# A change to a kernel

A Trainium2 kernel in raw Bass. Each change is traced through the code before it is run; then its result is given, and at the end why.

## The inputs

From the reference program:

~~~python
D_MODEL = 1024
BATCH = 1
SEQ = 512
DEPTH = 1
DEC_BATCH = 8
DEC_SEQ = 16
PAST_LEN = 256
CHUNK = 64
Q_BLOCK = 128
EPS = 1e-6
FOX_HEADS = 8
FOX_HEAD_DIM = 64
FOX_WIDTH = FOX_HEADS * FOX_HEAD_DIM
FORGET_BIAS_INIT = 2.0
MLA_HEADS = 8
MLA_NOPE_DIM = 64
MLA_ROPE_DIM = 32
MLA_V_DIM = 64
MLA_Q_LORA = 256
MLA_KV_LORA = 128
MLA_WIDTH = MLA_HEADS * MLA_V_DIM
ROPE_BASE = 10000.0
MIX_WIDTH = FOX_WIDTH + MLA_WIDTH
OFF_FQ = 0
OFF_FK = OFF_FQ + FOX_WIDTH
OFF_FV = OFF_FK + FOX_WIDTH
OFF_FF = OFF_FV + FOX_WIDTH
OFF_CQ = OFF_FF + FOX_HEADS
OFF_CKV = OFF_CQ + MLA_Q_LORA
OFF_KR = OFF_CKV + MLA_KV_LORA
IN_WIDTH = OFF_KR + MLA_ROPE_DIM
PEER_HEADS = 8
PEER_N_KEYS = 128
PEER_EXPERTS = PEER_N_KEYS * PEER_N_KEYS
PEER_KEY_DIM = 256
PEER_HALF = PEER_KEY_DIM // 2
PEER_TOPK = 16
PEER_TOK_BLOCK = 128
kernel_name = "fox_mla_peer_streaming_step"
F32 = jnp.float32
_drawn_inputs = setup_inputs
def setup_inputs(seed: int = 0) -> dict:
    key = jax.random.key(seed)
    ks = jax.random.split(key, 24)
    n = jax.random.normal
    D = D_MODEL
    return {
        "x_prompt": n(ks[0], (BATCH, SEQ, D), F32),
        "x_sample": n(ks[1], (DEC_BATCH, DEC_SEQ, D), F32),
        "cache_fox_k": n(ks[2], (DEPTH, DEC_BATCH, PAST_LEN, FOX_HEADS, FOX_HEAD_DIM), F32),
        "cache_fox_v": n(ks[3], (DEPTH, DEC_BATCH, PAST_LEN, FOX_HEADS, FOX_HEAD_DIM), F32),
        "cache_fox_logf": jax.nn.log_sigmoid(FORGET_BIAS_INIT + n(ks[4], (DEPTH, DEC_BATCH, PAST_LEN, FOX_HEADS), F32)),
        "cache_mla_ckv": n(ks[5], (DEPTH, DEC_BATCH, PAST_LEN, MLA_KV_LORA), F32),
        "cache_mla_krope": n(ks[6], (DEPTH, DEC_BATCH, PAST_LEN, MLA_ROPE_DIM), F32),
        "g_mix": 1.0 + 0.02 * n(ks[7], (DEPTH, D), F32),
        "w_in": n(ks[8], (DEPTH, D, IN_WIDTH), F32) * D ** -0.5,
        "b_f": FORGET_BIAS_INIT + 0.1 * n(ks[9], (DEPTH, FOX_HEADS), F32),
        "g_q": 1.0 + 0.02 * n(ks[10], (DEPTH, MLA_Q_LORA), F32),
        "w_uq": n(ks[11], (DEPTH, MLA_Q_LORA, MLA_HEADS * (MLA_NOPE_DIM + MLA_ROPE_DIM)), F32) * MLA_Q_LORA ** -0.5,
        "g_kv": 1.0 + 0.02 * n(ks[12], (DEPTH, MLA_KV_LORA), F32),
        "w_ukv": n(ks[13], (DEPTH, MLA_KV_LORA, MLA_HEADS * (MLA_NOPE_DIM + MLA_V_DIM)), F32) * MLA_KV_LORA ** -0.5,
        "w_o": n(ks[14], (DEPTH, MIX_WIDTH, D), F32) * MIX_WIDTH ** -0.5,
        "g_ffn": 1.0 + 0.02 * n(ks[15], (DEPTH, D), F32),
        "w_pq": n(ks[16], (DEPTH, D, PEER_HEADS * PEER_KEY_DIM), F32) * D ** -0.5,
        "peer_sub_keys": n(ks[17], (DEPTH, 2, PEER_HEADS, PEER_N_KEYS, PEER_HALF), F32) * PEER_HALF ** -0.5,
        "peer_u": n(ks[18], (DEPTH, PEER_EXPERTS, D), F32) * D ** -0.5,
        "peer_v": n(ks[19], (DEPTH, PEER_EXPERTS, D), F32) * PEER_HEADS ** -0.5,
        "g_final": 1.0 + 0.02 * n(ks[20], (D,), F32),
    }
def setup_inputs(seed=0):
    import zlib
    import numpy as np
    out = dict(_drawn_inputs(seed))
    spreads = {}
    factors = {'g_mix': 2.823, 'g_q': 6.605, 'g_kv': 3.053, 'g_final': 8.645, 'g_ffn': 5.769}
    for name, (base, spread) in spreads.items():
        noise = np.random.default_rng([zlib.crc32(name.encode()), seed]).standard_normal(out[name].shape)
        drawn = base * np.exp(spread * noise) if base else spread * noise
        out[name] = __import__('jax').numpy.asarray(drawn.astype(out[name].dtype))
    for name, factor in factors.items():
        out[name] = (out[name] * factor).astype(out[name].dtype)
    return out
~~~

## The kernel

This version passes the check below. Parts that the changes do not touch are left out, as marked.

~~~python
from contextlib import ExitStack
import numpy as np
import concourse.bass as bass
from concourse import mybir
F32 = mybir.dt.float32
F32R = mybir.dt.float32r
BF16 = mybir.dt.bfloat16
U32 = mybir.dt.uint32
ALU = mybir.AluOpType
ACT = mybir.ActivationFunctionType
AX = mybir.AxisListType
P = 128
D = 1024
KD = D // P
SEQ, DB, DS, PAST = 512, 8, 16, 256
TP = SEQ // P
T = TP + 1
NT = T * P
FH, HD = 8, 64
MH, NOPE, ROPE, VD = 8, 64, 32, 64
QL, KVL = 256, 128
L = PAST + DS
# ... lines 23 to 25 left out
MLA_SCALE = float(NOPE + ROPE) ** -0.5
PH, NK, TK = 8, 128, 16
# ... lines 28 to 31 left out
NEG = -1e30
GROUP = 2
TD = 3
NTD = TD * P
# ... lines 36 to 45 left out
PARTS = 4
PART = CHUNK // PARTS
LAST_ORDER = [*range(TD, T), *range(TD)]
def peer_step_kernel(nc, t_in, t_out):
    base, end = 16512, 229344
    class Region:
        def __init__(self, at):
            self.at = at
        def __call__(self, name, shape, dtype=F32):
# ... lines 55 to 57 left out
            assert self.at <= end, (name, self.at)
            return t
    with ExitStack() as ctx:
        def sem(name):
            return ctx.enter_context(nc.semaphore(name))
        r = Region(base)
        ident = r("ident", [P, P])
# ... lines 65 to 70 stand in the diff
        selh = r("selh", [P, FH, P], BF16)
        selb = r("selb", [P, DB, P])
        cb = r("cb", [P, 3 * P + DS], BF16)
        gm = r("gm", [P, KD])
        bfb = r("bfb", [P, T, FH])
        gq = r("gq", [P, QL])
        gkv = r("gkv", [P, KVL])
        fv = r("fv", [P, T, FH * HD])
        zt_at = r.at
        zT = r("zT", [P, T, 4, P])
        fqT = r("fqT", [P, 4, NT])
        kt_at = r.at
        kT = r("kT", [P, 4, NT])
        ncT = r("ncT", [P, SEQ])
        nc3 = r("nc3", [P, SEQ], BF16)
        nc_mid = r("nc_mid", [P, SEQ], BF16)
        w_uv = r("w_uv", [P, MH * VD])
        wu_at = r.at
        w_uq = r("w_uq", [P, 2, MH, P])
# ... lines 90 to 100 left out
        qps = z("qps", [P, DB, MH, DS])
        qrs = z("qrs", [P, DB, MH, DS])
# ... lines 103 to 113 left out
        assert wv_at + 4 * KD * FH * HD <= wk_at
        sq = Region(a1.at)("sq", [P, KD, NT])
# ... lines 116 to 121 left out
        h_lo = Region(a_at)("h_lo", [P, KD, NT], F32R)
# ... lines 123 to 125 left out
        wq_lo = Region(wq_at)("wq_lo", [P, KD, FH * HD], F32R)
        h_hi2 = [Region(at)(f"h_hi{n}", [P, KD // 2, NT], F32R) for n, at in enumerate((zt_at, kt_at))]
        def h_hi(k):
            return h_hi2[k // (KD // 2)][:, k % (KD // 2)]
        a2 = Region(a_at)
# ... lines 131 to 139 stand in the diff
        vs = s1("vs", [P, 2, 2, FH * HD])
        ckTs = s1("ckTs", [P, 2, L])
        krTs = s1("krTs", [P, 2, L])
        assert s1.at <= zr_at
        s2 = Region(r2_at)
        kTs = s2("kTs", [P, 2, 4, L])
        vn = s2("vn", [P, 2, FH * HD])
        ckr = s2("ckr", [P, 2, 2, KVL])
        ckn = s2("ckn", [P, 2, KVL])
        lfs = s2("lfs", [P, L])
        ncS = s2("ncS", [P, L])
        assert s2.at <= a_at
# ... lines 152 to 175 left out
        hh = hd("hh", [P, KD, NTD], F32R)
# ... lines 177 to 236 left out
        spill = nc.dram_tensor("gate_matrix", [CHUNKS, P, NK, CHUNK], F32, kind="Internal").ap()
        ps = ctx.enter_context(nc.psum_tensor("ps", [P, 8, 512], F32))
# ... lines 239 to 249 left out
        nc_ready, ncs_ready, lfs_loaded = sem("nc_ready"), sem("ncs_ready"), sem("lfs_loaded")
        mq_done, mq_nope, mq_rope = sem("mq_done"), sem("mq_nope"), sem("mq_rope")
        mk_done, mk_copied, kr_copied = sem("mk_done"), sem("mk_copied"), sem("kr_copied")
        qp_done, qs_ready, qbd_ready = sem("qp_done"), sem("qs_ready"), sem("qbd_ready")
        s_done, max_ready, exp_done, p_ready = sem("s_done"), sem("max_ready"), sem("exp_done"), sem("p_ready")
# ... lines 255 to 261 stand in the diff
            sem(n) for n in ("out_done", "x2_ready", "ss2_ready", "rt2_ready", "h2_ready"))
        h2t_done, h2t_copied = sem("h2t_done"), sem("h2t_copied")
        pq_done, pq_copied, sc_done, sc_copied, sc_read = (
            sem(n) for n in ("pq_done", "pq_copied", "sc_done", "sc_copied", "sc_read"))
# ... lines 266 to 283 left out
        dots_done, gelu_done, wts_ready, half_done, acc_done = (
            sem(n) for n in ("dots_done", "gelu_done", "wts_ready", "half_done", "acc_done"))
        ss3_ready, rt4_ready, y_ready, y_stored = (
            sem(n) for n in ("ss3_ready", "rt4_ready", "y_ready", "y_stored"))
# ... lines 288 to 311 stand in the diff
        block = ctx.enter_context(nc.Block())
        @block.sync
        def _(sp):
            ld = sp.dma_start
            ld(ones[:], t_in["ones"]).then_inc(first_loaded, 16)
            ld(gm[:], t_in["gm"]).then_inc(first_loaded, 16)
            for n in range(2):
                k = slice(n * KD // 2, (n + 1) * KD // 2)
                ld(hT[:, k], t_in["xT"][:, k]).then_inc(x_loaded[n], 16)
            ld(wr[:], t_in["wr"]).then_inc(wr_loaded, 16)
            for dst, name in ((ident, "ident"), (c_rope, "c_rope"), (c_rrow, "c_rrow"),
                              (cb, "cb"), (bfb, "bfb"), (gq, "gq"), (gkv, "gkv")):
                ld(dst[:], t_in[name]).then_inc(c_loaded, 16)
            ld(selh[0:96], t_in["selh"]).then_inc(c_loaded, 16)
            ld(selb[0:DB * FH], t_in["selb"]).then_inc(c_loaded, 16)
# ... lines 327 to 330 left out
            sp.wait_ge(meansq, 1)
# ... lines 332 to 335 left out
            rows = lambda name: t_out[name].rearrange("(t p) c -> p t c", p=P)
# ... lines 337 to 341 left out
            ld(rows("krope"), krl[:, :, 64:64 + ROPE]).then_inc(state_stored, 16)
            sp.wait_ge(state_stored, 16 * 5)
            sp.wait_ge(tr_copied, 10)
            ld(lfs[0:64, 0:PAST], t_in["past_logf"]).then_inc(lfs_loaded, 16)
            new_logf = t_out["logf"][SEQ:NT].rearrange("(b q) h -> b h q", b=DB)
            for b in range(DB):
                ld(lfs[b * FH:(b + 1) * FH, PAST:L], new_logf[b], allow_slow_non_contiguous=True).then_inc(lfs_loaded, 16)
            def load_batch(b):
                s = b % 2
                if b == 0:
                    sp.wait_ge(qs_ready, 3)
                    sp.wait_ge(mk_copied, 8)
                if b >= 2:
                    sp.wait_ge(pv_done, batch_read(b - 2))
                q = batch_loaded[s]
                new = slice(SEQ + b * DS, SEQ + (b + 1) * DS)
                ld(kTs[:, s, :, 0:PAST], t_in["past_k"][b]).then_inc(q, 16)
                ld(vs[:, s], t_in["past_v"][b].rearrange("(j p) c -> p j c", p=P)).then_inc(q, 16)
                ld(vn[0:DS, s], t_out["fv"][new]).then_inc(q, 16)
                ld(ckTs[:, s, 0:PAST], t_in["past_ckvT"][b]).then_inc(q, 16)
# ... lines 362 to 371 stand in the diff
            sp.wait_ge(o_copied, 8)
            sp.wait_ge(lat_copied, 1)
            ld(x2[:], t_in["xr"].rearrange("(t p) c -> p t c", p=P)).then_inc(late_loaded, 16)
            ld(gffn[:], t_in["gffn"]).then_inc(late_loaded, 16)
            ld(gfin[:], t_in["gfin"]).then_inc(late_loaded, 16)
            ld(iota[:], t_in["iota"]).then_inc(late_loaded, 16)
            for h in range(PH):
                if h >= 2:
                    sp.wait_ge(pq_done, h - 1)
                ld(wpq[:, h % 2], t_in["wpq"][h]).then_inc(wpq_loaded[h % 2], 16)
                if h == 1:
                    sp.wait_ge(out_done, T)
# ... lines 384 to 387 left out
            sp.wait_ge(eidx_ready, 1)
            load_u(slice(0, 1), 0)
            sp.sem_inc(stage_free, 2)
# ... lines 391 to 399 left out
            with sp.Fori(0, TG) as t:
                with sp.Fori(0, GI) as j:
# ... lines 402 to 407 left out
                    for step in range(STEPS):
                        n, s = i * STEPS + step, step % PER
                        sp.wait_ge(a_done, n + 1)
                        load_u(bass.ds((n + 1) % BLOCKS, 1), (s + 1) % PER)
                        sp.wait_ge(av_done, n + 1)
                        ld(vb[:, s], t_in["peer_v"][bass.ds(n * P, P), :]).then_inc(vb_loaded[s], 16)
            sp.wait_ge(ub_loaded[0], 16 * (BLOCKS // PER + 1))
            for u, t in enumerate(LAST_ORDER):
                sp.wait_ge(y_ready, u + 1)
                ld(t_out["y"][t * P:(t + 1) * P], yout[:, t]).then_inc(y_stored, 16)
            sp.wait_ge(y_stored, 16 * T)
        @block.gpsimd
        def _(pool):
            links = [0]
            def link(ins):
                links[0] += 1
                ins.then_inc(pool_chain, 1)
                pool.wait_ge(pool_chain, links[0])
            pool.wait_ge(tr_copied, 5)
            pool.wait_ge(proj_done, 23)
            for h in range(MH):
# ... lines 429 to 440 stand in the diff
                s = b % 2
                new = slice(b * DS, (b + 1) * DS)
                if b == 0:
                    pool.wait_ge(state_stored, 16 * 5)
                    pool.wait_ge(qs_ready, 3)
                    pool.wait_ge(mk_copied, 8)
                    pool.wait_ge(tr_copied, 10)
                if b >= 2:
                    pool.wait_ge(pv_done, batch_read(b - 2))
                for i, (dst, src) in enumerate(((kTs[:, s, :, PAST:L], kT[:, :, SEQ + b * DS:SEQ + (b + 1) * DS]),
                                                (ckTs[:, s, PAST:L], zT[:, TP, 2, new]),
                                                (krTs[64:96, s, PAST:L], zT[64:96, TP, 3, new]))):
                    nc.gpsimd.tensor_copy(dst, src).then_inc(new_keys, 1)
                    pool.wait_ge(new_keys, 3 * b + i + 1)
# ... lines 455 to 460 left out
            def decode(pair, parts):
# ... lines 462 to 467 left out
                for c, oh, dst in parts:
# ... lines 469 to 475 left out
                    for s in range(2):
                        ins = nc.gpsimd.tensor_tensor(dst[:, :, bass.ds((pair * 2 + s) * TK, TK)],
# ... lines 478 to 507 left out
        def _(act):
            links = [0]
            A = nc.scalar.activation
            def link(ins):
                links[0] += 1
                ins.then_inc(act_chain, 1)
                act.wait_ge(act_chain, links[0])
# ... lines 515 to 557 left out
            for u in range(10):
                act.wait_ge(tr_done, u + 1)
                bank = ps[:, 6 + u % 2].rearrange("p (c k) -> p c k", c=4)
# ... lines 561 to 564 left out
            for h in range(MH):
                b = 3 * (h % 2)
                act.wait_ge(mq_done, h + 1)
                A(qmT[0:NOPE, h, 0:SEQ], ps[0:NOPE, b], ACT.Copy, scale=MLA_SCALE)
                A(qmT[0:NOPE, h, SEQ:NT], ps[0:NOPE, b + 2, 0:P], ACT.Copy, scale=MLA_SCALE).then_inc(mq_nope, 1)
            for u in range(12):
                act.wait_ge(mk_done, u + 1)
                bank = ps[:, u % 4]
                if u < 8:
                    A(kmT[0:NOPE, u], bank[0:NOPE], ACT.Copy).then_inc(mk_copied, 1)
                else:
                    A(vm[:, u - 8], bank, ACT.Copy).then_inc(mk_copied, 1)
            for g in range(2):
# ... lines 578 to 580 left out
                A(qps[:, :, 4 * g:4 * g + 4, :].rearrange("p b h q -> p h b q"),
                  ps[:, 4 + g].rearrange("p (h b q) -> p h b q", h=4, b=DB), ACT.Copy).then_inc(qs_ready, 1)
            act.wait_ge(mq_rope, MH)
            A(qrs[64:96].rearrange("p b h q -> p h b q"),
# ... lines 585 to 606 stand in the diff
                if n_ >= 2:
                    copy_transposed(n_ - 2)
            for t in range(T):
                act.wait_ge(ss2_ready, t + 1)
                A(small[:, 45 + t:46 + t], small[:, 40 + t:41 + t], ACT.Sqrt, scale=1.0 / D,
                  bias=eps_col[:, 0:1]).then_inc(rt2_ready, 1)
                if t == T - 1:
                    act.wait_ge(h2t_copied, 2 * t)
                    A(hh[:], h2T[:, :, 0:NTD], ACT.Copy).then_inc(hh_ready, 1)
                for g in range(2):
                    act.wait_ge(h2t_done, 2 * t + g + 1)
                    A(h2T[:, 4 * g:4 * g + 4, t * P:(t + 1) * P],
                      ps[:, 4 + g].rearrange("p (c k) -> p c k", c=4), ACT.Copy).then_inc(h2t_copied, 1)
            def copy_queries(h):
# ... lines 621 to 624 left out
                A(pq[:, s, :, 0:SEQ], ps[:, 0:2, :], ACT.Copy)
# ... lines 626 to 645 left out
            def scale_two(quarter):
                act.wait_ge(asel_ones, quarter + 1)
                for k in range(PART - 2, PART):
                    tok = quarter * PART + k
                    ins = A(asel[:, quarter % PARTS, k], asel[:, quarter % PARTS, k], ACT.Copy, scale=gT[:, tok:tok + 1])
# ... lines 651 to 668 left out
            with act.Fori(0, TG) as t:
                with act.Fori(0, GI) as j:
                    i = t * GI + j
                    for step in range(STEPS):
# ... lines 673 to 676 left out
                        A(vh[:, s % 2], vb[:, s], ACT.Copy).then_inc(vh_ready, 1)
                        act.wait_ge(ub_loaded[nxt], 16 * turn + (32 if nxt == 0 else 16))
                        act.wait_ge(a_done, n + 3)
                        A(uh[:, nxt % 2], ub[:, nxt], ACT.Copy).then_inc(uh_ready, 1)
# ... lines 681 to 685 left out
                        A(acth[:, s % 2], actv[:, s % 2], ACT.Copy).then_inc(acth_ready, 1)
            for u, t in enumerate(LAST_ORDER[:TG]):
                act.wait_ge(ss3_ready, u + 1)
                A(small[:, 45 + t:46 + t], small[:, 40 + t:41 + t], ACT.Sqrt, scale=1.0 / D,
                  bias=eps_col[:, 0:1]).then_inc(rt4_ready, 1)
            for t in range(TD):
                act.wait_ge(dense_done, t + 1)
                link(A(yout[:, t], ps[:, 2 * t:2 * t + 2].rearrange("p a b -> p (a b)"), ACT.Square,
                       accum_out=small[:, 40 + t:41 + t]))
                A(small[:, 45 + t:46 + t], small[:, 40 + t:41 + t], ACT.Sqrt, scale=1.0 / D,
                  bias=eps_col[:, 0:1]).then_inc(rt4_ready, 1)
# ... lines 697 to 703 stand in the diff
                mm(ps[:, 0, :], ones[:], sq[:, k, 0:SEQ], start=(k == 0), stop=(k == KD - 1))
                last = mm(ps[:, 1, 0:P], ones[:], sq[:, k, SEQ:NT], start=(k == 0), stop=(k == KD - 1))
            last.then_inc(meansq, 1)
            for n in range(23):
                if n >= 4:
                    pe.wait_ge(proj_copied, n - 3)
                bank = ps[:, 2 + n % 4]
                if n in (0, 5, 10, 15):
                    pe.wait_ge(w_split, n // 5 + 1)
                for k in range(KD):
                    if n == 0:
                        pe.wait_ge(h_split, k + 1)
                    if n < 15:
                        rows = slice(n % 5 * P, (n % 5 + 1) * P)
                        w_hi, w_lo = ((wr_hi, wr_lo), (wk_hi, wk_lo), (wv_hi, wv_lo))[n // 5]
                        out = bank[:, 0:w_hi.shape[2]]
                        a_hi, a_lo, b_hi, b_lo = h_hi(k)[:, rows], h_lo[:, k, rows], w_hi[:, k, :], w_lo[:, k, :]
                    else:
                        c, part = divmod(n - 15, 2)
# ... lines 723 to 727 left out
                    last = mm(out, a_lo, b_hi, start=False, stop=(k == KD - 1))
                last.then_inc(proj_done, 1)
            pe.wait_ge(c_loaded, 16 * 9)
            for u in range(10):
# ... lines 732 to 738 left out
                for c in range(4):
                    last = tr(ps[:, 6 + u % 2, c * P:(c + 1) * P], src[c], ident[:])
# ... lines 741 to 744 left out
            for h in range(MH):
# ... lines 746 to 749 left out
                for k in range(2):
                    on = dict(start=(k == 0), stop=(k == 1))
                    mm(ps[0:96, b, :], w_uq[:, k, h, 0:96], zT[:, 0:TP, k, :], **on)
                    mm(ps[64:96, b + 1, :], w_uq[:, k, h, 96:P], zT[:, 0:TP, k, :], **on)
                for k in range(2):
                    mm(ps[0:96, b + 2, 0:P], w_uq[:, k, h, 0:96], zT[:, TP, k, :], start=(k == 0), stop=(k == 1))
                for k in range(2):
                    last = mm(ps[64:96, b + 2, P:2 * P], w_uq[:, k, h, 96:P], zT[:, TP, k, :],
                              start=(k == 0), stop=(k == 1))
                last.then_inc(mq_done, 1)
            pe.wait_ge(mq_nope, MH)
            pe.wait_ge(mq_rope, MH)
            for u in range(12):
                if u >= 4:
                    pe.wait_ge(mk_copied, u - 3)
                if u < 8:
                    mm(ps[0:NOPE, u % 4], w_uk[:, u], zT[:, 0:TP, 2, :], start=True, stop=True).then_inc(mk_done, 1)
                else:
                    mm(ps[:, u % 4], zT[:, u - 8, 2, :], w_uv[:], start=True, stop=True).then_inc(mk_done, 1)
            for h in range(MH):
                last = mm(ps[:, 4 + h // 4, (h % 4) * P:(h % 4 + 1) * P], w_ukT[0:NOPE, h], qmT[0:NOPE, h, SEQ:NT],
                          start=True, stop=True)
# ... lines 772 to 855 stand in the diff
                    scores(n)
                if 2 <= n < ALL + 2:
# ... lines 858 to 864 stand in the diff
            last.then_inc(up_done, 1)
            def project_out(t):
                if t == 0:
                    pe.wait_ge(wo_loaded, 16)
                    pe.wait_ge(o_copied, 8)
# ... lines 870 to 872 left out
                for j in range(2):
                    for c in range(8):
                        last = mm(ps[:, 2 * (t % 2) + j], oT[:, c, t * P:(t + 1) * P], w_o[:, c, j * 512:(j + 1) * 512],
                                  start=(c == 0), stop=(c == 7))
                last.then_inc(out_done, 1)
            def transpose_h2(t):
                pe.wait_ge(h2_ready, t + 1)
                for g in range(2):
                    if t >= 1:
                        pe.wait_ge(h2t_copied, 2 * (t - 1) + g + 1)
                    for c in range(4):
                        k = 4 * g + c
                        last = tr(ps[:, 4 + g, c * P:(c + 1) * P], h2[:, t, k * P:(k + 1) * P], ident[:])
# ... lines 886 to 896 left out
            def sample_queries(h):
                if h == 0:
                    pe.wait_ge(h2t_copied, 2 * T)
                for c in range(2):
                    for k in range(KD):
                        last = mm(ps[:, 2, c * P:(c + 1) * P], wpq[:, h % 2, k, c * P:(c + 1) * P], h2T[:, k, SEQ:NT],
# ... lines 903 to 992 left out
        def _(dve):
            V = nc.vector
            links = [0]
            def link(ins):
                links[0] += 1
                ins.then_inc(dve_chain, 1)
                dve.wait_ge(dve_chain, links[0])
# ... lines 1000 to 1018 left out
            for t in range(T):
                for q, (off, width) in enumerate(((R_CQ, QL), (R_CKV, KVL))):
                    a = zr[:, t, off:off + width]
                    ins = V.tensor_tensor_reduce(out=(cqn, ckvn)[q][:, t], in0=a, in1=a, scale=1.0, scalar=0.0, op0=ALU.mult,
# ... lines 1023 to 1050 left out
            lf = prob[0:FH, 0, :]
            link(V.tensor_scalar(lf.rearrange("p (t k) -> p t k", t=TP), zT[0:FH, 0:TP, 3, :], -1.0, None, ALU.mult))
            link(V.memset(prob[0:64, 1, :], 1.0))
            link(V.tensor_tensor_scan(ncT[0:FH], prob[0:FH, 1, :], lf, 0.0, ALU.mult, ALU.add))
            rest = prob[0:FH, 0, :]
            link(V.tensor_copy(nc3[0:FH], ncT[0:FH]))
            link(V.tensor_tensor(rest, ncT[0:FH], nc3[0:FH], ALU.subtract))
            link(V.tensor_copy(nc_mid[0:FH], rest))
            V.tensor_copy(nc3[32:32 + FH], nc_mid[0:FH])
            link(V.tensor_tensor(rest, rest, nc_mid[0:FH], ALU.subtract))
            V.tensor_copy(nc3[64:64 + FH], rest).then_inc(nc_ready, 1)
            rr = slice(64, 96)
            for h in range(MH):
                b = 3 * (h % 2)
                dve.wait_ge(mq_done, h + 1)
# ... lines 1066 to 1108 stand in the diff
                if 1 <= n_ <= ALL:
                    normalise(n_ - 1)
                if n_ >= 4:
                    copy_out(n_ - 4)
            dve.wait_ge(up_done, 1)
            V.tensor_copy(oT[:, 4:8, SEQ:NT], ps[:, 7].rearrange("p (c k) -> p c k", c=4)).then_inc(lat_copied, 1)
            dve.wait_ge(late_loaded, 64)
            for t in range(T):
                dve.wait_ge(out_done, t + 1)
                V.tensor_tensor(x2[:, t], x2[:, t], ps[:, 2 * (t % 2):2 * (t % 2) + 2].rearrange("p a b -> p (a b)"),
                                ALU.add).then_inc(x2_ready, 1)
                dve.wait_ge(x2_ready, t + 1)
                V.tensor_tensor_reduce(out=h2[:, t], in0=x2[:, t], in1=x2[:, t], scale=1.0, scalar=0.0, op0=ALU.mult,
                                       op1=ALU.add, accum_out=small[:, 40 + t:41 + t]).then_inc(ss2_ready, 1)
                dve.wait_ge(rt2_ready, t + 1)
                link(V.reciprocal(small[:, 45 + t:46 + t], small[:, 45 + t:46 + t]))
                V.scalar_tensor_tensor(out=h2[:, t], in0=x2[:, t], scalar=small[:, 45 + t:46 + t], in1=gffn[:],
                                       op0=ALU.mult, op1=ALU.mult).then_inc(h2_ready, 1)
            dve.wait_ge(hh_ready, 1)
            V.tensor_tensor(hl[:], h2T[:, :, 0:NTD], hh[:].bitcast(F32), ALU.subtract).then_inc(hl_ready, 1)
# ... lines 1129 to 1131 left out
            def head_pair(pair):
                q = [0]
                def step(ins):
# ... lines 1135 to 1138 left out
                def top16(src, rest, val, idx, read=None):
                    for a, v in zip(src, val):
                        ins = V.max(v[:, 0:8], a)
                    step(ins)
                    for a, r_, v, i_ in zip(src, rest, val, idx):
                        V.max_index(i_[:, 0:8], v[:, 0:8], a)
                        ins = V.match_replace(r_, v[:, 0:8], a, NEG)
# ... lines 1146 to 1148 left out
                    for r_, v in zip(rest, val):
                        ins = V.max(v[:, 8:16], r_)
                    step(ins)
                    for r_, v, i_ in zip(rest, val, idx):
                        ins = V.max_index(i_[:, 8:16], v[:, 8:16], r_)
# ... lines 1154 to 1302 left out
    c_rope = np.stack([cos.T[j % 16], sin.T[j % 16] * sign], 1) * np.float32(MLA_SCALE)
    c_rrow = np.stack([cos, sin]).reshape(2, T, P, 16).transpose(2, 0, 1, 3)
    selh = np.zeros((3, 32, FH, P), mybir.dt.np(BF16))
    selh[:, np.arange(FH), np.arange(FH)] = 1
    selb = np.zeros((DB, FH, DB, FH, DS), np.float32)
# ... lines 1308 to 1311 left out
    fmask = np.where(k <= q, 0, NEG)
    mmask = np.where(k // 64 <= q // 64, 0, NEG)
    nmask = np.where(np.arange(DS)[None] <= q % DS, 0, NEG)
    cb = np.concatenate([np.eye(P), fmask, mmask, nmask], 1).astype(mybir.dt.np(BF16))
# ... lines 1316 to 1351 left out
def kernel(**inputs):
# ... lines 1353 to 1360 left out
    for name, shape in _OUTS.items():
        t_out[name] = nc.dram_tensor(f"out_{name}", shape, F32, kind="ExternalOutput").ap()
# ... lines 1363 to 1370 left out
~~~

## The check

Each version is built for the chip and then run in the instruction-level simulator with its race detector on. The run must end, and the outputs must be finite and agree with the reference within bounds. A version can fail by a data race, a semaphore race, a deadlock, NaN or inf, wrong values, a read of memory that it has not written, or a refusal by the build. The simulator fills memory that was never written with NaN and refuses most reads of bytes that still belong to an earlier tile. The race detector takes semaphore waits and drains, with what follows from them, as order. Queue order serves between TensorE's matmuls and transposes, except in the row-tile case below; on another engine it does not order a compute instruction's write after an earlier compute instruction's read, whatever the distance. It also counts as data races, when nothing orders them, two engines on one PSUM bank and 32-partition quadrant, reads included; two matmuls from different row tiles of one tiling mode into one bank and quadrant; and two Pool instructions in which different Q7 cores both read or both write the same 16 partitions, the cores being counted from each operand's start partition. A wait on an engine's compute instruction covers its earlier compute instructions. Most reads of SBUF or PSUM bytes last written under another tensor's name are refused, padding included.

## Change 1, to the kernel above

~~~diff
--- before.py
+++ after.py
@@ -65,6 +65,7 @@
         ones = r("ones", [P, P])
         small = r("small", [P, 64])
         eps_col = r("eps_col", [P, 8])
+        stat = r("stat", [P, 2, 6])
         late_at = r.at
         c_rope = r("c_rope", [P, 2, NT])
         c_rrow = r("c_rrow", [P, 2, T, ROPE // 2])
@@ -131,9 +132,9 @@
         qmT = a2("qmT", [P, MH, NT])
         kmT = a2("kmT", [P, MH, SEQ])
         vm = a2("vm", [P, TP, MH * VD])
-        prob = a2("prob", [P, 4, SEQ])
-        probT = a2("probT", [P, 3, SEQ])
-        qbd = a2("qbd", [P, 4, DB, FH, DS])
+        prob = a2("prob", [P, 6, SEQ])
+        probT = a2("probT", [P, 2, 2, SEQ])
+        qbd = a2("qbd", [P, 4, DB, 2, DS])
         oT = a2("oT", [P, 8, NT])
         latT = a2("latT", [P, MH, P])
         s1 = Region(wu_at)
@@ -255,7 +256,7 @@
         pt_done, pt_copied, pv_done, o_copied = sem("pt_done"), sem("pt_copied"), sem("pv_done"), sem("o_copied")
         so_copied, lat_copied = sem("so_copied"), sem("lat_copied")
         batch_loaded = [sem("batch_loaded0"), sem("batch_loaded1")]
-        new_keys = sem("new_keys")
+        new_keys, mask_rows = sem("new_keys"), sem("mask_rows")
         up_done = sem("up_done")
         wo_loaded, late_loaded, wpq_loaded = sem("wo_loaded"), sem("late_loaded"), [sem("wpq0"), sem("wpq1")]
         out_done, x2_ready, ss2_ready, rt2_ready, h2_ready = (
@@ -288,24 +289,22 @@
         act_chain, dve_chain, dve_loop, pool_chain = (
             sem(n) for n in ("act_chain", "dve_chain", "dve_loop", "pool_chain"))
         wait_carrier = sem("wait_carrier")
-        UNITS, SAMPLES = 64, 2 * DB
         plan = []
-        for m in range(UNITS):
-            plan.append(("prompt", m))
-            plan += [("sample", k) for k in range(SAMPLES) if 8 + 7 * k // 2 == m + 1]
+        for m in range(32):
+            plan.append(("mla" if m < 16 else "fox", m % 16 // 4, (3, 0, 2, 1)[m % 4]))
+            plan += [("sample", b, 0) for b in range(DB) if 5 + 7 * b // 2 == m + 1]
         ALL = len(plan)
-        assert ALL == UNITS + SAMPLES
-        place = {unit_: n for n, unit_ in enumerate(plan)}
-        def is_prompt(n):
-            return plan[n][0] == "prompt"
-        def unit(n):
-            m = plan[n][1]
-            pair, hh, i = m // 8, m // 4 % 2, m % 4
-            return 1 - pair // 4, pair % 4, hh, i, (i + 1) * P
+        assert ALL == 32 + DB
+        place = {step: n for n, step in enumerate(plan)}
+        FOX_START, MLA_STOP = place["fox", 0, 3], place["mla", 3, 1] + 1
         def keys_of(n):
-            return unit(n)[4] if is_prompt(n) else L
+            kind, _, i = plan[n]
+            return L if kind == "sample" else (i + 1) * P
+        def pair_of(n):
+            kind, c, _ = plan[n]
+            return (kind == "fox") * 4 + c
         def batch_read(b):
-            return place["sample", 2 * b + 1] + 1
+            return place["sample", b, 0] + 1
         square = [P, 2 * T, TK, TK]
         def both(x):
             return x[:].rearrange("p s t k -> p (s t) k" if len(x.shape) == 4 else "p s t a b -> p (s t) a b")
@@ -362,10 +361,9 @@
                 ld(krTs[64:96, s, 0:PAST], t_in["past_krT"][b]).then_inc(q, 16)
                 ld(ckr[:, s], t_in["past_ckv"][b].rearrange("(j p) c -> p j c", p=P)).then_inc(q, 16)
                 ld(ckn[0:DS, s], t_out["ckv"][new]).then_inc(q, 16)
-            mla_read = place["prompt", UNITS // 2 - 1] + 1
             for b in range(DB):
-                if b >= 2 and batch_read(b - 3 if b > 2 else 0) <= mla_read < batch_read(b - 2):
-                    sp.wait_ge(pv_done, mla_read)
+                if b >= 2 and batch_read(b - 3 if b > 2 else 0) <= MLA_STOP < batch_read(b - 2):
+                    sp.wait_ge(pv_done, MLA_STOP)
                     ld(w_o[:], t_in["w_o"]).then_inc(wo_loaded, 16)
                 load_batch(b)
             sp.wait_ge(up_done, 1)
@@ -429,12 +427,23 @@
                 nc.gpsimd.tensor_copy(kmT[64:96, h, :].rearrange("p (t k) -> p t k", t=TP),
                                       zT[64:96, 0:TP, 3, :]).then_inc(kr_copied, 1)
                 pool.wait_ge(kr_copied, h + 1)
+            first, second = ([x.rearrange("p h (i k) -> p h i k", i=TP)[:, :, :, y * 64:(y + 1) * 64]
+                              for x in (qmT[96:96 + TP, :, 0:SEQ], kmT[96:96 + TP])] for y in range(2))
+            tile_of = ident[96:96 + TP, 96:96 + TP].unsqueeze(1).unsqueeze(3).broadcast_to([TP, MH, TP, 64])
+            nc.gpsimd.memset(second[0], 0.0).then_inc(mask_rows, 1)
+            pool.wait_ge(mask_rows, 1)
+            nc.gpsimd.memset(first[1], 0.0).then_inc(mask_rows, 1)
+            pool.wait_ge(mask_rows, 2)
+            nc.gpsimd.tensor_copy(first[0], tile_of).then_inc(mask_rows, 1)
+            pool.wait_ge(mask_rows, 3)
+            nc.gpsimd.tensor_scalar(second[1], tile_of, NEG, None, ALU.mult).then_inc(mask_rows, 1)
+            pool.wait_ge(mask_rows, 4)
             link(nc.gpsimd.memset(qbd[:], 0.0))
             pool.wait_ge(proj_copied, 23)
             for c in range(4):
                 for hh in range(2):
                     rows = slice(64 * hh, 64 * hh + 64)
-                    nc.gpsimd.tensor_copy(qbd[rows, c, :, 2 * c + hh, :],
+                    nc.gpsimd.tensor_copy(qbd[rows, c, :, hh, :],
                                           fqT[rows, c, SEQ:NT].rearrange("p (b q) -> p b q", b=DB)).then_inc(qbd_ready, 1)
                     pool.wait_ge(qbd_ready, 2 * c + hh + 1)
             for b in range(DB):
@@ -585,22 +594,22 @@
               qmT[64:96, :, SEQ:NT].rearrange("p h (b q) -> p h b q", b=DB), ACT.Copy).then_inc(qs_ready, 1)
             def exponentials(n):
                 nk = keys_of(n)
-                act.wait_ge(max_ready, n + 1)
-                if n >= 4:
-                    act.wait_ge(pt_done, n - 3)
-                A(prob[:, n % 4, 0:nk], ps[:, n % 3, 0:nk], ACT.Exp, bias=small[:, 32 + n % 4:33 + n % 4],
-                  accum_out=small[:, 36 + n % 4:37 + n % 4]).then_inc(exp_done, 1)
+                if n >= 3:
+                    act.wait_ge(pt_done, n - 2)
+                for u in (2 * n, 2 * n + 1):
+                    act.wait_ge(max_ready, u + 1)
+                    A(prob[:, u % 6, 0:nk], ps[:, u % 3, 0:nk], ACT.Exp, bias=stat[:, 0, u % 6:u % 6 + 1],
+                      accum_out=stat[:, 1, u % 6:u % 6 + 1]).then_inc(exp_done, 1)
             def copy_transposed(n):
                 act.wait_ge(pt_done, n + 1)
-                if n >= 3:
-                    act.wait_ge(pv_done, n - 2)
-                bank = ps[:, 3 + n % 2]
-                if is_prompt(n):
+                if n >= 2:
+                    act.wait_ge(pv_done, n - 1)
+                if plan[n][0] != "sample":
                     nk = keys_of(n)
-                    A(probT[:, n % 3, 0:nk], bank[:, 0:nk], ACT.Copy).then_inc(pt_copied, 1)
+                    A(probT[:, n % 2, :, 0:nk], ps[:, 3:5, 0:nk], ACT.Copy).then_inc(pt_copied, 1)
                 else:
-                    A(probT[:, n % 3, 0:PAST], bank[:, 0:PAST], ACT.Copy)
-                    A(probT[0:DS, n % 3, PAST:PAST + P], bank[0:DS, PAST:PAST + P], ACT.Copy).then_inc(pt_copied, 1)
+                    A(probT[:, n % 2, :, 0:PAST], ps[:, 3:5, 0:PAST], ACT.Copy)
+                    A(probT[0:DS, n % 2, :, PAST:PAST + P], ps[0:DS, 3:5, PAST:PAST + P], ACT.Copy).then_inc(pt_copied, 1)
             for n_ in range(ALL + 2):
                 if n_ < ALL:
                     exponentials(n_)
@@ -697,7 +706,7 @@
         @block.tensor
         def _(pe):
             mm, tr = nc.tensor.matmul, nc.tensor.transpose
-            identb, fmask, mmask, nmask = cb[:, 0:P], cb[:, P:2 * P], cb[:, 2 * P:3 * P], cb[:, 3 * P:3 * P + DS]
+            identb, fmask, nmask = cb[:, 0:P], cb[:, P:2 * P], cb[:, 3 * P:3 * P + DS]
             pe.wait_ge(first_loaded, 32)
             for k in range(KD):
                 pe.wait_ge(squares, k + 1)
@@ -772,84 +781,83 @@
                 if h % 4 == 3:
                     last.then_inc(qp_done, 1)
             def scores(n):
-                bank = ps[:, n % 3]
-                if n >= 3:
-                    pe.wait_ge(exp_done, n - 2)
+                banks = [ps[:, (2 * n + x) % 3] for x in range(2)]
+                if n >= 2:
+                    pe.wait_ge(exp_done, 2 * n - 1)
                 if n == 0:
                     pe.wait_ge(mk_copied, 12)
                     pe.wait_ge(kr_copied, MH)
-                if n == place["prompt", UNITS // 2]:
+                    pe.wait_ge(mask_rows, 4)
+                if n == FOX_START:
                     pe.wait_ge(nc_ready, 1)
-                if is_prompt(n):
-                    kind, c, hh, i, nk = unit(n)
-                    h = 2 * c + hh
-                    diag = bank[:, i * P:(i + 1) * P]
-                    if kind == 0:
-                        rows = slice(64 * hh, 64 * hh + 64)
-                        mm(bank[:, 0:nk], fqT[rows, c, i * P:(i + 1) * P], kT[rows, c, 0:nk], start=True, stop=False)
-                        mm(bank[:, 0:nk], selh[0:96, h], nc3[0:96, 0:nk], start=False, stop=False)
-                        mm(diag, identb, fmask, start=False, stop=True).then_inc(s_done, 1)
-                    else:
-                        mm(bank[:, 0:nk], qmT[0:96, h, i * P:(i + 1) * P], kmT[0:96, h, 0:nk], start=True, stop=False)
-                        mm(diag, identb, mmask, start=False, stop=True).then_inc(s_done, 1)
+                kind, c, i = plan[n]
+                nk = keys_of(n)
+                if kind == "mla":
+                    for x in range(2):
+                        mm(banks[x][:, 0:nk], qmT[0:96 + TP, 2 * c + x, i * P:(i + 1) * P], kmT[0:96 + TP, 2 * c + x, 0:nk],
+                           start=True, stop=True).then_inc(s_done, 1)
                     return
-                b, kind = divmod(plan[n][1], 2)
-                s = b % 2
-                if kind == 0:
-                    pe.wait_ge(batch_loaded[s], 16 * 7 * (b // 2 + 1))
-                    pe.wait_ge(new_keys, 3 * (b + 1))
-                    if b == 0:
-                        pe.wait_ge(qbd_ready, 8)
-                        pe.wait_ge(ncs_ready, 1)
-                        pe.wait_ge(qs_ready, 3)
-                    for c in range(4):
-                        mm(bank[:, 0:L], qbd[:, c, b].rearrange("p h q -> p (h q)"), kTs[:, s, c], start=(c == 0), stop=False)
-                    mm(bank[:, 0:L], selb[0:64, b], ncS[0:64], start=False, stop=False)
-                    mm(bank[:, PAST:L], identb, nmask, start=False, stop=True).then_inc(s_done, 1)
-                else:
-                    mm(bank[:, 0:L], qps[:, b].rearrange("p h q -> p (h q)"), ckTs[:, s], start=True, stop=False)
-                    mm(bank[:, 0:L], qrs[64:96, b].rearrange("p h q -> p (h q)"), krTs[64:96, s],
-                       start=False, stop=True).then_inc(s_done, 1)
+                if kind == "fox":
+                    for x in range(2):
+                        rows = slice(64 * x, 64 * x + 64)
+                        mm(banks[x][:, 0:nk], fqT[rows, c, i * P:(i + 1) * P], kT[rows, c, 0:nk], start=True, stop=False)
+                    for x in range(2):
+                        mm(banks[x][:, 0:nk], selh[0:96, 2 * c + x], nc3[0:96, 0:nk], start=False, stop=False)
+                        mm(banks[x][:, i * P:nk], identb, fmask, start=False, stop=True).then_inc(s_done, 1)
+                    return
+                b, s = c, c % 2
+                pe.wait_ge(batch_loaded[s], 16 * 7 * (b // 2 + 1))
+                pe.wait_ge(new_keys, 3 * (b + 1))
+                if b == 0:
+                    pe.wait_ge(qbd_ready, 8)
+                    pe.wait_ge(ncs_ready, 1)
+                    pe.wait_ge(qs_ready, 3)
+                for c in range(4):
+                    mm(banks[0][32 * c:32 * c + 32, 0:L], qbd[:, c, b].rearrange("p h q -> p (h q)"), kTs[:, s, c],
+                       start=True, stop=False)
+                mm(banks[0][:, 0:L], selb[0:64, b], ncS[0:64], start=False, stop=False)
+                mm(banks[0][:, PAST:L], identb, nmask, start=False, stop=True).then_inc(s_done, 1)
+                mm(banks[1][:, 0:L], qps[:, b].rearrange("p h q -> p (h q)"), ckTs[:, s], start=True, stop=False)
+                mm(banks[1][:, 0:L], qrs[64:96, b].rearrange("p h q -> p (h q)"), krTs[64:96, s],
+                   start=False, stop=True).then_inc(s_done, 1)
             def transpose_probabilities(n):
                 pe.wait_ge(p_ready, n + 1)
-                if n >= 2:
-                    pe.wait_ge(pt_copied, n - 1)
+                if n >= 1:
+                    pe.wait_ge(pt_copied, n)
                 nk = keys_of(n)
-                for c in range((nk + P - 1) // P):
-                    w = min(P, nk - c * P)
-                    last = tr(ps[0:w, 3 + n % 2, c * P:(c + 1) * P], prob[:, n % 4, c * P:c * P + w], ident[:])
+                for x in range(2):
+                    for k in range((nk + P - 1) // P):
+                        w = min(P, nk - k * P)
+                        last = tr(ps[0:w, 3 + x, k * P:(k + 1) * P], prob[:, (2 * n + x) % 6, k * P:k * P + w], ident[:])
                 last.then_inc(pt_done, 1)
             def values(n):
                 pe.wait_ge(pt_copied, n + 1)
-                pT = probT[:, n % 3]
-                if is_prompt(n):
-                    kind, c, hh, i, nk = unit(n)
-                    pair = plan[n][1] // 8
-                    if plan[n][1] % 8 == 0 and pair >= 2:
+                pT = probT[:, n % 2]
+                kind, c, i = plan[n]
+                if kind != "sample":
+                    pair = pair_of(n)
+                    if i == 3 and pair >= 2:
                         pe.wait_ge(o_copied, pair - 1)
-                    rows = slice(64 * hh, 64 * hh + 64)
                     for k in range(i + 1):
-                        v = (fv, vm)[kind][:, k, (2 * c + hh) * 64:(2 * c + hh + 1) * 64]
-                        last = mm(ps[rows, 5 + pair % 2, i * P:(i + 1) * P], v, pT[:, k * P:(k + 1) * P],
-                                  start=(k == 0), stop=(k == i))
+                        for x in range(2):
+                            v = (vm if kind == "mla" else fv)[:, k, (2 * c + x) * 64:(2 * c + x + 1) * 64]
+                            last = mm(ps[64 * x:64 * x + 64, 5 + pair % 2, i * P:(i + 1) * P], v, pT[:, x, k * P:(k + 1) * P],
+                                      start=(k == 0), stop=(k == i))
                     last.then_inc(pv_done, 1)
                     return
-                m = plan[n][1]
-                b, kind = divmod(m, 2)
-                s = b % 2
-                if m >= 1:
-                    pe.wait_ge(so_copied, m)
-                bank = ps[:, 7]
-                for c in range(4 if kind == 0 else 1):
+                b, s = c, c % 2
+                if b >= 1:
+                    pe.wait_ge(so_copied, b)
+                for c in range(4):
                     for k in range(3):
                         rows = slice(0, P if k < 2 else DS)
-                        on = dict(start=(k == 0), stop=(k == 2))
-                        if kind == 0:
-                            v = vs[:, s, k, c * P:(c + 1) * P] if k < 2 else vn[0:DS, s, c * P:(c + 1) * P]
-                            last = mm(bank[:, 32 * c:32 * c + 32], v, pT[rows, k * P + 32 * c:k * P + 32 * c + 32], **on)
-                        else:
-                            v = ckr[:, s, k] if k < 2 else ckn[0:DS, s]
-                            last = mm(bank[:, 0:P], v, pT[rows, k * P:(k + 1) * P], **on)
+                        v = vs[:, s, k, c * P:(c + 1) * P] if k < 2 else vn[0:DS, s, c * P:(c + 1) * P]
+                        mm(ps[:, 7, 32 * c:32 * c + 32], v, pT[rows, 0, k * P + 32 * c:k * P + 32 * c + 32],
+                           start=(k == 0), stop=(k == 2))
+                for k in range(3):
+                    rows = slice(0, P if k < 2 else DS)
+                    v = ckr[:, s, k] if k < 2 else ckn[0:DS, s]
+                    last = mm(ps[:, 7, P:2 * P], v, pT[rows, 1, k * P:(k + 1) * P], start=(k == 0), stop=(k == 2))
                 last.then_inc(pv_done, 1)
             for n in range(ALL + 3):
                 if n < ALL:
@@ -858,7 +866,7 @@
                     transpose_probabilities(n - 2)
                 if n >= 3:
                     values(n - 3)
-            pe.wait_ge(so_copied, SAMPLES)
+            pe.wait_ge(so_copied, DB)
             for h in range(MH):
                 last = mm(ps[64 * (h % 2):64 * (h % 2) + 64, 7, (h // 2) * P:(h // 2 + 1) * P],
                           w_uv[:, h * VD:(h + 1) * VD], latT[:, h], start=True, stop=True)
@@ -1066,43 +1074,43 @@
                 t1, t2 = prob[rr, 2], prob[rr, 3]
                 V.tensor_tensor(t1, ps[rr, b], c_rope[rr, 0, 0:SEQ], ALU.mult)
                 V.tensor_tensor(t2, ps[rr, b + 1], c_rope[rr, 1, 0:SEQ], ALU.mult)
-                V.tensor_tensor(probT[rr, 0, 0:P], ps[rr, b + 2, 0:P], c_rope[rr, 0, SEQ:NT], ALU.mult)
-                link(V.tensor_tensor(probT[rr, 1, 0:P], ps[rr, b + 2, P:2 * P], c_rope[rr, 1, SEQ:NT], ALU.mult))
+                V.tensor_tensor(probT[rr, 0, 0, 0:P], ps[rr, b + 2, 0:P], c_rope[rr, 0, SEQ:NT], ALU.mult)
+                link(V.tensor_tensor(probT[rr, 0, 1, 0:P], ps[rr, b + 2, P:2 * P], c_rope[rr, 1, SEQ:NT], ALU.mult))
                 V.tensor_tensor(qmT[rr, h, 0:SEQ], t1, t2, ALU.add)
-                V.tensor_tensor(qmT[rr, h, SEQ:NT], probT[rr, 0, 0:P], probT[rr, 1, 0:P], ALU.add).then_inc(mq_rope, 1)
+                V.tensor_tensor(qmT[rr, h, SEQ:NT], probT[rr, 0, 0, 0:P], probT[rr, 0, 1, 0:P], ALU.add).then_inc(mq_rope, 1)
                 dve.wait_ge(mq_rope, h + 1)
             dve.wait_ge(lfs_loaded, 16 * (1 + DB))
             link(V.tensor_scalar(lfs[0:64], lfs[0:64], -1.0, None, ALU.mult))
             V.tensor_tensor_scan(ncS[0:64], prob[0:64, 1, 0:L], lfs[0:64], 0.0, ALU.mult, ALU.add).then_inc(ncs_ready, 1)
             dve.wait_ge(ncs_ready, 1)
             def row_max(n):
-                dve.wait_ge(s_done, n + 1)
-                V.tensor_reduce(small[:, 32 + n % 4:33 + n % 4], ps[:, n % 3, 0:keys_of(n)], AX.X, ALU.max,
-                                negate=True).then_inc(max_ready, 1)
+                for u in (2 * n, 2 * n + 1):
+                    dve.wait_ge(s_done, u + 1)
+                    V.tensor_reduce(stat[:, 0, u % 6:u % 6 + 1], ps[:, u % 3, 0:keys_of(n)], AX.X, ALU.max,
+                                    negate=True).then_inc(max_ready, 1)
             def normalise(n):
-                dve.wait_ge(exp_done, n + 1)
-                q = small[:, 36 + n % 4:37 + n % 4]
-                link(V.reciprocal(q, q))
-                pr = prob[:, n % 4, 0:keys_of(n)]
-                V.tensor_scalar(pr, pr, q, None, ALU.mult).then_inc(p_ready, 1)
+                dve.wait_ge(exp_done, 2 * n + 2)
+                x = 2 * n % 6
+                link(V.reciprocal(stat[:, 1, x:x + 2], stat[:, 1, x:x + 2]))
+                for x in (x, x + 1):
+                    pr = prob[:, x, 0:keys_of(n)]
+                    ins = V.tensor_scalar(pr, pr, stat[:, 1, x:x + 1], None, ALU.mult)
+                ins.then_inc(p_ready, 1)
             def copy_out(n):
+                kind, c, i = plan[n]
+                if kind != "sample":
+                    if i == 1:
+                        dve.wait_ge(pv_done, n + 1)
+                        V.tensor_copy(oT[:, 4 * (kind == "mla") + c, 0:SEQ], ps[:, 5 + pair_of(n) % 2]).then_inc(o_copied, 1)
+                    return
                 dve.wait_ge(pv_done, n + 1)
-                if is_prompt(n):
-                    if plan[n][1] % 8 == 7:
-                        kind, c = unit(n)[:2]
-                        V.tensor_copy(oT[:, 4 * kind + c, 0:SEQ], ps[:, 5 + plan[n][1] // 8 % 2]).then_inc(o_copied, 1)
-                    return
-                b, kind = divmod(plan[n][1], 2)
-                bank = ps[:, 7, 0:P]
-                new = slice(SEQ + b * DS, SEQ + (b + 1) * DS)
-                if kind == 0:
-                    for hh in range(2):
-                        rows = slice(64 * hh, 64 * hh + 64)
-                        ins = V.tensor_copy(oT[rows, 0:4, new],
-                                            bank[rows].rearrange("p (c x) -> p c x", c=4)[:, :, DS * hh:DS * hh + DS])
-                    ins.then_inc(so_copied, 1)
-                else:
-                    V.tensor_copy(latT[:, :, b * DS:(b + 1) * DS], bank.rearrange("p (h q) -> p h q", h=MH)).then_inc(so_copied, 1)
+                new = slice(SEQ + c * DS, SEQ + (c + 1) * DS)
+                for x in range(2):
+                    rows = slice(64 * x, 64 * x + 64)
+                    V.tensor_copy(oT[rows, 0:4, new],
+                                  ps[rows, 7, 0:P].rearrange("p (c x) -> p c x", c=4)[:, :, DS * x:DS * x + DS])
+                V.tensor_copy(latT[:, :, c * DS:(c + 1) * DS],
+                              ps[:, 7, P:2 * P].rearrange("p (h q) -> p h q", h=MH)).then_inc(so_copied, 1)
             for n_ in range(ALL + 4):
                 if n_ < ALL:
                     row_max(n_)
~~~

### Trace

1. Hunks in order.
 - `stat` [P,2,6] is added in `r`, 48 bytes per partition before any padding.
 - `prob` goes to 6 slots, `probT` to [P,2,2,SEQ], and `qbd` to a head axis of 2.
 - Semaphore `mask_rows` is added.
 - `plan` becomes 32 pair steps plus 8 sample steps, with `FOX_START`, `MLA_STOP` and `pair_of`.
 - SP: the `w_o` load gates on `MLA_STOP`.
 - Pool: four writes to rows 96:100 of `qmT`/`kmT`, and a `qbd` index change.
 - ACT: `exponentials` makes two per step (u = 2n, 2n+1), and `copy_transposed` covers banks 3:5.
 - PE: `scores` fills banks (2n+x)%3. `transpose_probabilities` and `values` take pairs, and the sample results use bank 7, columns 0:256.
 - DVE: `row_max`, `normalise` and `copy_out` are rewritten for pairs.

2. Space. `prob` grows from 8192 to 12288 bytes, `probT` from 6144 to 8192, and `qbd` shrinks from 16384 to 4096. Region `a2` is therefore 6144 bytes smaller. `stat` adds 48 bytes, before any padding, to `r`, whose total cannot be formed because lines are left out. Nothing printed exceeds a limit.

3. Plan. Samples follow prompt m when 5+7b//2 == m+1: b=0 at m=4, b=1 at m=7, b=2 at m=11, b=3 at m=14, b=4 at m=18. The last MLA step, m=15, is place 19 and carries i=1, since `(3, 0, 2, 1)[3]` is 1; `MLA_STOP` is 20. `batch_read(3)` = 19 and `batch_read(4)` = 24, so only b=6 meets 19 <= 20 < 24, and `w_o` is loaded once. ALL = 40.

4. Mask rows. Are they the same mask as `mmask`? The query feature t is 1 for the first half of tile t (`first[0]`) and 0 in the second half. The key feature t is 0 in the first half and NEG in the second (`second[1]`). The product is NEG exactly for the same tile, query half 0 and key half 1, which is where `k // 64 <= q // 64` fails. The identity block 96:100 by 96:100 supplies the diagonal.
 Bytes: `h_lo` sits at `a_at` with 8*640*4 = 20480 bytes, the same bytes as `qmT`. Pool waits `proj_done` 23 before writing there, and PE's reads of `h_lo` precede that increment. `ident` is loaded, because `tr_copied` 5 follows PE's `c_loaded` wait of 16*9. PE waits `mask_rows` 4. Each Pool write is awaited before the next. Closed.

5. Sample scores. `qbd[:, c, b]` is 32 columns, written to partitions 32c..32c+31. Head 2c+hh lands at row 32c+16hh+q, the order of the old eight-head layout. Each start clears its own quadrant of the bank only, as the Trainium skill's PSUM page states, so four starts do not disturb each other. `selb` then adds over all 128 partitions. Closed.

6. Score semaphore counts. Every kind increments `s_done` twice per step: MLA one per x, fox one per x at the `fmask` matmul, sample one per bank. `row_max` waits u+1, `exponentials` waits `max_ready` u+1, and `normalise` waits `exp_done` 2n+2. These agree.

7. Score banks. Step n uses units 2n and 2n+1 in banks u%3, so a bank is reused from unit u-3. Is every reuse guarded? The guard is
 `if n >= 2: pe.wait_ge(exp_done, 2 * n - 1)`.
 - n=2: units 4, 5 in banks 1, 2; previous users are units 1, 2; the wait is 3, which covers unit 2.
 - n=20: units 40, 41; previous users are 37, 38; the wait is 39, which covers 38.
 - n=39: units 78, 79; previous users are 75, 76; the wait is 77.
 - n=0: units 0, 1 in banks 0, 1; PE waits `mk_copied` 12 for the earlier copies.
 - n=1: units 2, 3 in banks 2 and 3%3 = 0. Bank 0 holds unit 0, and no wait is executed because 1 < 2.

8. Does anything else hold PE at n=1? `plan[1]` is ("mla", 0, 0), so neither the `n == 0` nor the `FOX_START` waits apply. The MLA branch issues its two matmuls directly. In the driver loop `transpose_probabilities`, with its `p_ready` wait, begins at loop index 2 and follows `scores(2)`. PE therefore goes from the last matmul of `scores(0)` to the `scores(1)` matmuls with no wait between them.

9. Who still uses bank 0? `row_max(0)` on DVE waits `s_done` 1 and reads `ps[:, 0, 0:512]`, since i=3 gives 512 keys. ACT then reads the same range for `Exp` after `max_ready` 1. Unit 3 has i=0, so it writes `ps[:, 0, 0:128]` with start=True on all four quadrants. Neither read is ordered with that write: DVE and ACT wait on PE, but PE waits on neither until `exp_done` 3 at n=2. The Trainium skill's PSUM page says that two engines on one bank and quadrant at the same time raise a collision, reads included. This is a write over bytes still to be read, and the race detector does not need an unlucky schedule to see it.

10. Remaining slots. `prob` slot u%6 is reused after three steps, and `pt_done` n-2 covers step n-3. `stat` row 0 is rewritten by DVE after `normalise(n-3)` has waited for those exponentials. Row 1 is rewritten by ACT after `pt_done`, which follows `p_ready`. `probT` slot n%2 waits `pv_done` n-1, covering step n-2. Banks 3 and 4 wait `pt_copied` n. All closed.

11. Values. The groups for x=0 and x=1 are open together in one bank, but on partitions 0:64 and 64:128, different quadrants, so the starts do not clear each other. The column blocks come in order 3, 0, 2, 1, each group closed before the next, and `copy_out` runs at i==1, the last of each pair. `o_copied` reaches 8. Bank 5+pair%2 waits `o_copied` pair-1 at i==3. Bank 7 waits `so_copied` b, whose increment sits on the last of three DVE copies and covers the earlier ones. Closed.

12. Deadlock. Pool reaches `mask_rows` 4 before any wait that depends on scores, and no printed wait exceeds its increments. Nothing printed stops the run before the second score step.

13. Weighing. The only fault found is the missing hold at n=1, where unit 3 takes bank 0 from unit 0. It is met at the second score step on every schedule, before any output value could be compared. The forecast is a data race on PSUM bank 0 between PE's write and the DVE and ACT reads.

Verdict before the run: it fails with a data race (chance of passing: 3 in 100).

### Result

The version failed with a data race.

~~~text
PsumBankConflict: PSUM bank conflict (core 0): DVE READ(ps) and the earlier PE WRITE(ps) both use PSUM bank 0, partitions 0-31, and nothing orders them: the earlier instruction is PE instruction #696 and engine DVE is only synchronized with PE instructions through #693.
Prior Instruction I-3028 :  PE Matmult out=[dt.float32@ps_set:[[4096, 128], [1, 128]]] in=[dt.float32@kmT_101_set+512:[[4096, 100], [1, 128]], dt.float32@qmT_100_set+640:[[5120, 100], [1, 128]]] start_tensor_calc=True stop_tensor_calc=True tile_size=(128, 128) tile_position=(0, 0)  update:S[s_done]++1
Current Instruction I-5208 : DVE TensorReduce wait:S[s_done]>=1 out=[dt.float32@stat_53_set:[[12, 128], [1, 1]]] in=[dt.float32@ps_set:[[4096, 128], [1, 512]]] op=AluOpType.max axis=AxisListType.X negate=True  update:S[max_ready]++1
~~~

## Trying a fix

Steps 7 to 9 found this fault: the message's PE Matmult I-3028 is unit 3's 128-column write of bank 0, and DVE TensorReduce I-5208, waiting `s_done`>=1, is unit 0's 512-column read. The repair is to extend the `exp_done` hold to n=1.

~~~diff
--- before.py
+++ after.py
@@ -783,5 +783,5 @@
             def scores(n):
                 banks = [ps[:, (2 * n + x) % 3] for x in range(2)]
-                if n >= 2:
+                if n >= 1:
                     pe.wait_ge(exp_done, 2 * n - 1)
                 if n == 0:
~~~

At n=1 the wait becomes `exp_done` 1, which follows unit 0's `Exp` and, through `max_ready` 1, its maximum; both reads of bank 0 then precede unit 3. Later steps keep their counts. No cycle arises, since unit 0 needs only `scores(0)`. No space changes. The remaining risk is a second fault hidden behind this early stop, chiefly in left-out users of the region whose tensors moved. Chance of passing: 85 in 100.

The patched version passed the check.

The run confirms the cure for the simulator; the patched version was not run on a chip. The wait for `exp_done` 1 stands before both matmuls of step 1, so unit 2, whose bank 2 is free, is also held behind unit 0's exponential. The forecast's "unit 0 needs only `scores(0)`" is false: DVE first passes `dve.wait_ge(ncs_ready, 1)`, which does not depend on step 1. The printed score code shows no second place to mend.

## Why change 1 failed

The deciding rule, that two engines may not use one PSUM bank and quadrant unordered, comes from the stated check. Before the change each step filled one bank, `ps[:, n % 3]`, so a bank first came round at n=3, exactly where `if n >= 3` began to wait. The Trainium skill's PSUM page says that such an overlap gives wrong data, and the matmul can overwrite scores still to be read, so a chip is exposed too (not run).

The trace in hindsight. The verdict before the run was right, and steps 7 to 9 decided it. The ACT `Exp` read in step 9 is a further victim that the message does not name. The patched version's pass, with only the guard altered, settles for the simulator the points on the mask rows, the sample groups, the slot reuse and deadlock (steps 4, 5, 10, 11, 12). Step 2 left the total of region `r` open because its lines are left out; that both versions were built and run shows that it fits.

To carry over. When a change alters how many buffers of a ring each step fills, recompute the first step at which a buffer comes round again, and check that the guard's starting condition includes it, or that another wait orders that reuse, as well as the steady-state wait value.
